# A change to a kernel

A Trainium2 kernel in raw Bass. Each change is traced through the code before it is run; then its result is given, and at the end why.

## The inputs

From the reference program:

~~~python
D_MODEL = 1024
BATCH = 1
SEQ = 1024
DEPTH = 1
MEM_LEN = 256
HEAD_DIM = 64
MIX_WIDTH = D_MODEL
DA_WIDTH = MIX_WIDTH // 2
SB_WIDTH = MIX_WIDTH - DA_WIDTH
DA_HEADS = DA_WIDTH // (2 * HEAD_DIM)
DA_V = 2 * HEAD_DIM
SB_HEADS = SB_WIDTH // HEAD_DIM
DA_Q_COLS = DA_HEADS * 2 * HEAD_DIM
DA_K_COLS = DA_HEADS * 2 * HEAD_DIM
DA_V_COLS = DA_HEADS * DA_V
SB_COLS = SB_HEADS * HEAD_DIM
IN_COLS = DA_Q_COLS + DA_K_COLS + DA_V_COLS + 3 * SB_COLS
ROT_DIM = HEAD_DIM // 4
ROPE_THETA = 500000.0
X_HEADS = 4
X_HEAD_DIM = D_MODEL // X_HEADS
D_FF = 4 * D_MODEL
Q_BLOCK = 128
EPS = 1e-6
MIX_WIDTH_2 = D_MODEL
ATTN_WIDTH = MIX_WIDTH_2 // 2
ATTN_Q_HEADS = ATTN_WIDTH // HEAD_DIM
ATTN_KV_HEADS = 2
KV_WIDTH = ATTN_KV_HEADS * HEAD_DIM
WINDOW = 128
ATTN_BLOCK = 128
RWKV_WIDTH = MIX_WIDTH_2 // 4
RWKV_HEADS = RWKV_WIDTH // HEAD_DIM
DECAY_LORA = 64
ICLR_LORA = 64
RWKV_LN_EPS = 64e-5
GLA_VAL_WIDTH = MIX_WIDTH_2 // 4
GLA_HEADS = 4
GLA_KEY_WIDTH = GLA_VAL_WIDTH // 2
def setup_inputs(seed=0):
    out = dict(first_inputs(seed))
    for name, value in second_inputs(seed + 1).items():
        if name != "x":
            out[name + "_2"] = value
    return out
def setup_inputs(seed=0):
    import zlib
    import numpy as np
    out = dict(_drawn_inputs(seed))
    spreads = {}
    factors = {'lambda_k1': 3.172,
     'lambda_q2': 3.367,
     'g_subln': 4.938,
     'g_cross': 8.0,
     'g_mem': 8.0,
     'g_mlp': 3.213,
     'norm_post_2': 4.094,
     'attn_sinks_2': 8.0,
     'rwkv_mu_w_2': 8.0,
     'rwkv_mu_a_2': 3.406,
     'rwkv_w2_2': 2.9,
     'rwkv_a0_2': 7.812,
     'rwkv_k_k_2': 11.116,
     'rwkv_k_a_2': 4.223,
     'rwkv_ln_w_2': 5.723,
     'rwkv_ln_b_2': 36.663,
     'gla_gk_b_2': 4.56,
     'gla_norm_w_2': 7.051}
    for name, (base, spread) in spreads.items():
        noise = np.random.default_rng([zlib.crc32(name.encode()), seed]).standard_normal(out[name].shape)
        drawn = base * np.exp(spread * noise) if base else spread * noise
        out[name] = __import__('jax').numpy.asarray(drawn.astype(out[name].dtype))
    for name, factor in factors.items():
        out[name] = (out[name] * factor).astype(out[name].dtype)
    return out
~~~

## The kernel

This version passes the check below. Parts that the changes do not touch are left out, as marked.

~~~python
import concourse.bass as bass
from concourse import mybir
from concourse.alu_op_type import AluOpType as ALU
from contextlib import ExitStack
import numpy as np
P = 128
D = 1024
T = 1024
KC = D // P
NT = T // P
HALF = 512
MEM = 256
EPS = 1e-6
# ... lines 14 to 17 left out
PAD = 8
# ... lines 19 to 83 left out
def program(nc, xT_d, memT_d, pos_d, vec_d, const_d, bias_d, lora_d, w_d, out_d):
    F = mybir.dt.float32
# ... lines 86 to 91 left out
    with ctx:
        def sb(name, shape, dt=F):
            return ctx.enter_context(nc.sbuf_tensor(name, shape, dt))
        def with_rounded(name, shape):
            n = 4 * int(np.prod(shape[1:]))
            t = ctx.enter_context(nc.sbuf_tensor(name, shape, F, align_bytes=64))
            at = nc.sbuf_base - n
            return t, nc.alloc_sbuf_tensor_at(name + "_r", shape, R, offset=at)
        sems = {}
        def S(name):
            if name not in sems:
                sems[name] = ctx.enter_context(nc.semaphore(name))
            return sems[name]
        PS = ctx.enter_context(nc.psum_tensor("PS", [P, 8 * HALF], F))
        def bank(b, n=1):
            return PS[:, b * HALF:(b + n) * HALF]
# ... lines 108 to 130 left out
        arena, arena_r = arena_t[:, :], arena_rt[:, :]
        def U(k, lo=0, hi=T):
# ... lines 133 to 141 left out
        def product(pe, out, a, b, start, stop):
            first = pe.matmul(out, a[0], b[0], start=start, stop=False)
            pe.matmul(out, a[0], b[1], start=False, stop=False)
            return first, pe.matmul(out, a[1], b[0], start=False, stop=stop)
        def high(e, out, x):
            return e.activation(out, x, ACT.Copy)
        def low(e, out, x, hi_part):
            return e.tensor_tensor(out, x, hi_part.bitcast(F), ALU.subtract)
# ... lines 150 to 159 left out
        UNIT_MAIN = 3 * UNITS
        LATER = w_d.shape[0] - 2 * UNIT_MAIN
        KV_ELSEWHERE = 5
# ... lines 163 to 167 left out
        def split_panel(pool, m, raw, came, place, taken=False):
            if not taken:
                out, src = panel_high(pool, raw, came, place)
                pool.tensor_tensor(out, src, cst("ones")[:, 0:1].broadcast_to([P, D]), ALU.mult).then_inc(S("w_high"), 1)
            pool.wait_ge(S("w_high"), m + 1)
            low(pool, w_lo[:, place, :], w_raw[:, raw, :], w_hi[:, place, :]).then_inc(S("w_split"), 1)
# ... lines 174 to 180 left out
        def take_mlp_panel(act, g, p):
            act.wait_ge(S("weight_free"), 16 * g + (UNIT_MAIN + 40 + p + CREDIT))
            out, src = panel_high(act, p % 2, 8 * g + (UNIT_MAIN - KV_ELSEWHERE + 20 + p // 2), p % 2)
            high(act, out, src).then_inc(S("w_high"), 1)
        def take_panel(act, n):
            act.wait_ge(S("weight_free"), UNIT_MAIN + n + CREDIT)
            out, src = panel_high(act, n % 2, n // 2 + (UNIT_MAIN - KV_ELSEWHERE), n % 2)
            high(act, out, src).then_inc(S("w_high"), 1)
# ... lines 189 to 191 left out
        NB = 6 * HALF
        NATURAL = [(k, h) for k in range(KC) for h in range(2)]
# ... lines 194 to 202 left out
        NORM_ROOTS = {"mix": [0, 1], "mem": [0], "x": [0, 1], "mlp": [0, 1], "fin": [0, 1], "fin1": [0, 1], "post": [0, 1]}
# ... lines 204 to 210 left out
        def norm_square(act, n, k, h, src, scale=1.0):
            act.activation(norm_sq[n](k)[:, norm_cols(n, h)], src, ACT.Square, scale=scale).then_inc(S("norm_sq_ready"), 1)
# ... lines 213 to 219 left out
        def norm_pe(pe, n, h):
# ... lines 221 to 227 left out
            at = 4 * HALF if n == "fin" else NB
# ... lines 229 to 237 left out
        def mix_add(dve, k):
            dve.wait_ge(S("norm_sq_ready"), norm_at(NORM_SQUARES, "mix", (k, 0)))
            if k > MIX_SUM + 1:
                dve.wait_ge(S("norm_added"), norm_at(NORM_ADDS, "mix", (k - 1, 0)))
            c, sq = norm_cols("mix", 0), norm_sq["mix"]
            dve.tensor_tensor(sq(MIX_SUM)[:, c], sq(MIX_SUM)[:, c], sq(k)[:, c], ALU.add).then_inc(S("norm_added"), 1)
        def mix_sum_pe(pe):
            c = norm_cols("mix", 0)
            for k in range(MIX_SUM + 1):
                if k < MIX_SUM:
                    pe.wait_ge(S("norm_sq_ready"), norm_at(NORM_SQUARES, "mix", (k, 0)))
                else:
                    pe.wait_ge(S("norm_added"), norm_at(NORM_ADDS, "mix", (KC - 1, 0)))
                m = pe.matmul(PS[:, NB + c.start:NB + c.stop], cst("ones"), norm_sq["mix"](k)[:, c], start=(k == 0), stop=(k == MIX_SUM))
            m.then_inc(S("norm_summed"), 1)
        def norm_root(act, n, h, rs):
            c = norm_cols(n, h)
            at = norm_at(NORM_ROOTS, n, h)
            act.wait_ge(S("norm_summed"), at)
            o = (4 * HALF if n == "fin" else NB) + c.start
            act.activation(rs[:, c], PS[:, o:o + c.stop - c.start], ACT.Ln, bias=cst("eps2" if n == "fin" else "eps"),
                           scale=1.0 / (D * EPS) if n == "fin1" else 1.0 / D)\
               .then_inc(S("norm_log"), 1)
            act.wait_ge(S("norm_log"), at)
            act.activation(rs[:, c], rs[:, c], ACT.Exp, scale=-0.5).then_inc(S("norm_rstd"), 1)
        def norm_ready(n, h):
# ... lines 264 to 270 stand in the diff
        def split_ready(n, pieces=None):
            return S("split_low"), split_from(n) + (SPLIT_PIECES[n] if pieces is None else pieces)
        def wait_split(pe, n, h):
            return lambda k: pe.wait_ge(*split_ready(n, KC * h + k + 1))
        def split_cols(n, h):
            return (0, MEM) if n == "mem" else (h * HALF, (h + 1) * HALF)
        def split_act(act, n, h, src, hi_place, ready, ks=range(KC), shift=None):
            lo, hi = split_cols(n, h)
            for k in ks:
                for sem, v in ready(k):
                    act.wait_ge(sem, v)
                if shift is None:
                    high(act, hi_place(k, lo, hi), src(k, lo, hi)).then_inc(S("split_high"), 1)
                else:
                    act.activation(hi_place(k, lo, hi), src(k, lo, hi), ACT.Identity, bias=shift(k)).then_inc(S("split_high"), 1)
        def split_dve(dve, n, h, src, hi_place, lo_place, norm=None, shift=None, ks=range(KC + 1)):
            lo, hi = split_cols(n, h)
            for k in ks:
                if norm is not None and k < KC:
# ... lines 290 to 292 left out
                    dve.scalar_tensor_tensor(src(k, lo, hi), source(k, lo, hi), gain(k), rs[:, lo:hi], ALU.mult, ALU.mult)\
                       .then_inc(S("norm_out"), 1)
                if k >= 1:
                    dve.wait_ge(S("split_high"), split_from(n) + KC * h + k)
                    hi_part = hi_place(k - 1, lo, hi)
                    if shift is None:
                        low(dve, lo_place(k - 1, lo, hi), src(k - 1, lo, hi), hi_part).then_inc(S("split_low"), 1)
                    else:
                        dve.scalar_tensor_tensor(lo_place(k - 1, lo, hi), src(k - 1, lo, hi), shift(k - 1), hi_part.bitcast(F),
                                                 ALU.add, ALU.subtract).then_inc(S("split_low"), 1)
# ... lines 303 to 358 left out
        ar = Arena()
# ... lines 360 to 379 left out
        N_DA = 4
# ... lines 381 to 407 left out
        def y1_act(act, n):
# ... lines 409 to 417 left out
            high(act, in_u(k, lo, hi), yT[:, k, lo:hi]).then_inc(S("split_high"), 1)
        def y1_dve(dve, n):
            k, lo, hi = Y1[n]
            dve.wait_ge(S("split_high"), split_from("y1") + n + 1)
            low(dve, in_y(k, lo, hi), yT[:, k, lo:hi], in_u(k, lo, hi)).then_inc(S("split_low"), 1)
        def y1_ready(pe, h):
            return lambda k: pe.wait_ge(*split_ready("y1", k + 1 + (h if k == KC - 1 else 0)))
# ... lines 425 to 436 left out
        def wo_pe(pe, q):
# ... lines 438 to 444 left out
            chunk_product(pe, g, bank(q % 4), u_y1, h, ready=y1_ready(pe, h) if q < 2 else None, order=range(0 if p < 2 else 4, KC),
                          free=first, at=0 if p < 2 else 4 * x - 4).then_inc(S("gemm_mm"), 1)
# ... lines 447 to 464 left out
        def chunk_pe(pe, c, part=None):
# ... lines 466 to 488 left out
            else:
# ... lines 490 to 493 left out
                if w == 0 and what == "q":
                    def ready(k):
                        if h == 0:
                            norm_pe_chunk(pe, "mix", 1, k)
                        wait_split(pe, "mix", h)(k)
# ... lines 499 to 501 left out
        def chunk_act(act, c):
# ... lines 503 to 506 left out
            b, cols = bank(n % 2), slice(h % 2 * HALF, (h % 2 + 1) * HALF)
# ... lines 508 to 522 left out
            if what == "o" and h == 1:
                act.wait_ge(*chunk_done(c))
                act.activation(osq, osq, ACT.Exp, scale=-0.5).then_inc(S("orstd_ready"), 1)
        def ada_dve(dve, i, x):
# ... lines 527 to 533 left out
            for y, half in enumerate((4 * P, 2 * P)):
                dve.wait_ge(S("ada_part"), 3 * n + y + 1)
                dve.tensor_tensor(w[:, :half], w[:, :half], w[:, half:2 * half], ALU.add).then_inc(S("ada_part"), 1)
# ... lines 537 to 547 left out
        def turn_tiles(pe, b, src, n=4):
# ... lines 549 to 603 left out
        def da_copy_turned(act, g, rds):
            for rd in rds:
                n = min(4, g % NT + 1 - 4 * rd) * P
                act.wait_ge(S("tr_ready"), turned(g, rd))
                act.activation(wgtT[:, 4 * P * rd:4 * P * rd + n], bank(6)[:, :n], ACT.Copy).then_inc(S("tr_copied"), 1)
        def da_take_o(act, i, h):
# ... lines 610 to 612 left out
            act.activation(oT[:, h * HALF:(h + 1) * HALF], bank(7), ACT.Copy).then_inc(S("o_evac"), 1)
# ... lines 614 to 664 left out
        ar = Arena()
        ar.at = at_da - 2 * T
# ... lines 667 to 684 left out
        def sb_scores(pe, g):
            w, s = N_DA + g // SB_N, g % SB_N
            t, lo, n, cols = sb_item(g)
# ... lines 688 to 703 left out
        def sb_turn(pe, g, rd):
            t, lo, n, cols = sb_item(g)
# ... lines 706 to 715 left out
        def sb_values(pe, g):
            w = N_DA + g // SB_N
            t, lo, n, cols = sb_item(g)
# ... lines 719 to 752 left out
        def sb_weights(act, g, rd):
            t, lo, n, cols = sb_item(g)
# ... lines 755 to 760 left out
        def sb_take_o(act, g):
# ... lines 762 to 765 left out
            act.activation(yT[:, w, t // 4 * HALF:(t // 4 + 1) * HALF], bank(7), ACT.Copy).then_inc(S("sb_o"), 1)
        def sb_act(act, g):
# ... lines 768 to 774 left out
            if g < SB_ALL:
                act.wait_ge(S("sb_abs"), g + 1)
                act.activation(sb_cols(ab, g), sb_cols(ab, g), ACT.Exp, scale=-1.0).then_inc(S("sb_exp"), 1)
# ... lines 778 to 798 left out
        def sb_dve(dve, g):
            if g < SB_ALL:
                j, s = divmod(g, SB_N)
                t, lo, n, cols = sb_item(g)
# ... lines 803 to 813 left out
                dve.tensor_tensor(sb_cols(Eb, g), sb_z(g), sb_cols(sp, g), ALU.subtract).then_inc(S("sb_e"), 1)
            if g < SB_ALL:
# ... lines 816 to 819 left out
                at = {(j, s): (N_DA + j, x) for j in range(3) for x, s in enumerate((2, 3, 5) if j == 0 else (1, 3, 5))}
                at.update({(2, 9): (UNITS - 1, 0), (2, 10): (UNITS - 1, 1), (3, 1): (UNITS - 1, 2)})
                for n in Y1_AT.get((j, s), ()):
                    y1_dve(dve, n)
                if (j, s) in at:
                    ada_dve(dve, *at[j, s])
# ... lines 826 to 834 left out
        ar = Arena()
        mraw = ar.take(KC * MEM).rearrange("p (k t) -> p k t", k=KC)
        mT = ar.take(KC * MEM).rearrange("p (k t) -> p k t", k=KC)
        mem_split_high, mem_split_low = (in_(arena_r[:, x * KC * MEM:(x + 1) * KC * MEM].rearrange("p (k t) -> p k t", k=KC))
                                         for x in range(2))
        mem_split = pair(mem_split_high, mem_split_low)
        m_rs, x_rs = ar.take(MEM), pos_f
        KcT = ar.take(KC * MEM).rearrange("p (k t) -> p k t", k=KC)
        Vc = ar.take(2 * D).rearrange("p (t f) -> p t f", t=2)
        VcT = arena[:, ar.at:ar.at + KC * MEM].rearrange("p (k t) -> p k t", k=KC)
        qcT = ar.take(KC * T).rearrange("p (k t) -> p k t", k=KC)
# ... lines 846 to 869 stand in the diff
        def kv_raw(n):
            if n >= 10 and n < 16:
                return qcT[:, n - 8, :], S("v_raw" + str((n - 10) // 2)), 32
            if n < 8 and n % 4 >= 2:
                return Vc[:, n % 2, :], S("k_raw" + str(n % 2)), 16 * (n // 4 + 1)
            return w_raw[:, n % 2, :], w_in[n % 2], 16 * (UNIT_MAIN + 4 + [0, 1, 4, 5, 8, 9, 16].index(n) // 2) + 16
        def kv_high(act, n):
# ... lines 877 to 879 left out
            high(act, w_hi[:, n % 2, :], raw).then_inc(S("w_high"), 1)
        def kv_low(dve, n):
            dve.wait_ge(S("w_high"), KV_AT + n + 1)
            low(dve, w_lo[:, n % 2, :], kv_raw(n)[0], w_hi[:, n % 2, :]).then_inc(S("w_split"), 1)
        def kv_pe(pe, n):
            panel_in(pe, KV_AT + n)
            pe.wait_ge(S("kv_evac"), n + 1)
            chunk_product(pe, KV_AT + n, bank(n % 4), mem_split, 0, MEM, ready=wait_split(pe, "mem", 0) if n == 0 else None)\
                .then_inc(S("gemm_mm"), 1)
        X_BESIDE = dict([(n, 1) for n in range(2, 16)] + [(16, 2)])
        def x_beside(n):
            done = sum(X_BESIDE.get(x, 0) for x in range(n))
            return [divmod(i, KC) for i in range(done, done + X_BESIDE.get(n, 0))]
        XQ_BANKS = (6, 7)
        XQ_AT = UNIT_MAIN + 24
        def xq_pe(pe, q):
            piece_pe(pe, "xq", XQ_AT, NATURAL, q, pair(in_u, in_y), ready=wait_split(pe, "x", q) if q < 2 else None, banks=XQ_BANKS)
# ... lines 897 to 903 stand in the diff
        def y2_fill(i, s):
            return range(3) if (i, s) == (2, 4) else range(3 * s + 3, 3 * s + 6) if i == 3 and s < 3 else ()
        XO_BANKS = (6, 7)
        def xo_early(pe, s):
            q, part = divmod(s - 1, 2)
            if part == 0 and q == 0:
                panel_in(pe, UNIT_MAIN + 32)
            xo_part(pe, q, range(3 * part, 3 * part + 3), part == 0 and q == 0)
        def xo_part(pe, q, ks, free=False):
            for k in ks:
                y2_ready(pe, q)(k)
                f, m = product(pe, bank(XO_BANKS[q]), W(UNIT_MAIN + 32, k), pair(in_u, in_y)(k, q * HALF, (q + 1) * HALF), k == 0, k == KC - 1)
# ... lines 916 to 921 stand in the diff
                piece_done(act, "xq", 15)
            act.wait_ge(S("x_o_evac"), 4 * (k // 2) + 2 * h + k % 2 + 1)
# ... lines 924 to 934 stand in the diff
            if i == 3 and 1 <= s <= 4:
                xo_early(pe, s)
        def x_pe(pe, i):
            pe.wait_ge(S("xq_evac"), 4 * i + 4 + len(XQ_BANKS))
# ... lines 939 to 944 stand in the diff
                        pe.wait_ge(S("x_exp"), 8 * i + 2 * s - 2)
# ... lines 946 to 953 stand in the diff
                if 1 <= s <= 4:
                    t = s - 1
                    if 4 * i + t >= 2:
                        pe.wait_ge(S("x_tlow"), 4 * i + t - 1)
                    pe.wait_ge(S("x_probs"), 8 * i + 2 * t + 2)
                    for kt in range(2):
                        for q in range(2):
                            m = pe.transpose(bank(2 + t % 2)[:, (2 * kt + q) * P:(2 * kt + q + 1) * P],
                                             Px[:, t % 2, q, kt * P:(kt + 1) * P], cst("ident"))
                    m.then_inc(S("x_turned"), 1)
                if s == 4:
                    x_beside_pe(pe, i, s)
# ... lines 966 to 987 stand in the diff
                    if 4 * i + s >= 2:
                        act.wait_ge(S("x_turned"), 4 * i + s - 1)
                    act.wait_ge(S("x_nmax"), 4 * i + s + 1)
                    for q in range(2):
# ... lines 992 to 1004 stand in the diff
                    for n in y2_fill(i, s):
                        y2_act(act, n)
# ... lines 1007 to 1014 stand in the diff
                    dve.tensor_copy(qcT[:, 2 * i + dc, h * HALF:(h + 1) * HALF], bank(4 + dc)).then_inc(S("x_o_evac"), 1)
            for s in range(6):
                if s < 4:
# ... lines 1018 to 1027 stand in the diff
                    t = s - 1
                    dve.wait_ge(S("x_exp"), 8 * i + 2 * t + 2)
                    dve.reciprocal(er[:, 2 * t:2 * t + 2], el[:, 2 * t:2 * t + 2]).then_inc(S("x_recip"), 1)
                    dve.wait_ge(S("x_recip"), 4 * i + t + 1)
                    for q in range(2):
                        dve.tensor_scalar(Px[:, t % 2, q, :], Px[:, t % 2, q, :], er[:, 2 * t + q:2 * t + q + 1], None,
                                          ALU.mult).then_inc(S("x_probs"), 1)
# ... lines 1035 to 1045 stand in the diff
        ar = Arena()
        ul = ar.take(KC * T).rearrange("p (k t) -> p k t", k=KC)
        hid = ar.take(KC * T).rearrange("p (k t) -> p k t", k=KC)
        rl = [t[:, x * HALF:(x + 1) * HALF] for t in (ar.take(T), pos_f) for x in range(2)]
        ul_r = arena_r[:, 0:KC * T].rearrange("p (k t) -> p k t", k=KC)
        hid_r = arena_r[:, KC * T:2 * KC * T].rearrange("p (k t) -> p k t", k=KC)
        f_rs = arena[:, 2 * KC * T:2 * KC * T + T]
        norm_sq["mlp"] = norm_sq["post"] = lambda k: hid[:, k, :]
# ... lines 1054 to 1057 left out
        def down_pieces(g):
            return DOWN_LAST if isinstance(g, int) and g == 3 else NATURAL
        def mlp_pe(pe, g, inside={}, after={}):
            pieces = FIRST_BY_HALF + [(KC + p, h) for p, h in down_pieces(g)]
            for q in range(32):
# ... lines 1063 to 1070 left out
                if isinstance(g, int) and g == 0 and p < 2:
                    ready = wait_split(pe, "mlp", h)
                if q in (16, 17):
                    ready = lambda k, h=h: pe.wait_ge(S("hid_split"), 16 * g + FIRST_BY_HALF.index((k, h)) + 1)
# ... lines 1075 to 1079 left out
        def mlp_act(act, g):
            for q in range(17):
# ... lines 1082 to 1088 left out
                if q >= 1:
                    c, h = FIRST_BY_HALF[q - 1]
                    cols = slice(h * HALF, (h + 1) * HALF)
                    act.wait_ge(S("hid_ready"), 16 * g + q)
                    high(act, y_r[:, c, cols], hid[:, c, cols]).then_inc(S("hid_high"), 1)
            for p in () if isinstance(g, int) and g == 3 else range(10, 18):
                take_mlp_panel(act, g, p)
        def mlp_dve(dve, g):
            for q in range(17):
# ... lines 1098 to 1101 left out
                if q >= 1:
                    c, h = FIRST_BY_HALF[q - 1]
                    cols = slice(h * HALF, (h + 1) * HALF)
                    dve.wait_ge(S("hid_high"), 16 * g + q)
                    low(dve, hid_r[:, c, cols], hid[:, c, cols], y_r[:, c, cols]).then_inc(S("hid_split"), 1)
# ... lines 1107 to 1116 left out
        def p2_pe(pe, q, ks=range(KC)):
# ... lines 1118 to 1124 left out
            for k in ks:
                if p < 2:
                    wait_split(pe, "u2", h)(k)
# ... lines 1128 to 1132 left out
        ar = Arena()
# ... lines 1134 to 1147 left out
        def p2_act(act, q):
            p, h = P2_PIECES[q]
            act.wait_ge(S("p2_mm"), q + 1)
            b, cols = bank(P2_BANK[q]), slice(h * HALF, (h + 1) * HALF)
            func, scale = ACT.Copy, 1.0
            if p < 4:
                dst, scale = aq[:, p, cols], 0.125
# ... lines 1155 to 1158 left out
            elif p == 6:
                dst, scale = gq[:, cols], 32 ** -0.5
# ... lines 1161 to 1174 left out
            act.activation(dst, b, func, scale=scale).then_inc(S("p2_evac"), 1)
# ... lines 1176 to 1191 left out
        def swa_pe(pe):
# ... lines 1193 to 1197 left out
            for s in range(19):
                if s < 16:
# ... lines 1200 to 1202 left out
                    for c in range(2):
                        for par in range(2):
                            r = slice(64 * par, 64 * par + 64)
                            src = ak if par == g else akx
# ... lines 1207 to 1234 left out
        def swa_act(act):
            act.wait_ge(S("v_turned"), V_WINDOW)
            act.activation(av.rearrange("p t f -> p (t f)"), bank(4, 2), ACT.Copy).then_inc(S("v_copied"), 1)
            for s in range(19):
                for q in swa_ends(s):
                    p2_act(act, q)
                if 2 <= s <= 17:
# ... lines 1242 to 1246 left out
                    act.activation(pTw[:, lo // P:2, :, :].rearrange("p k h q -> p (k h q)"), bank(4 + lo // P, 2 - lo // P),
                                   ACT.Copy).then_inc(S("sw_tcopied"), 1)
# ... lines 1249 to 1255 left out
        def swa_dve(dve):
# ... lines 1257 to 1262 left out
            low(dve, gl_lo, g_lora, gl_hi).then_inc(S("small_low"), 1)
# ... lines 1264 to 1289 left out
        ar = Arena()
        ar.at = at_g
# ... lines 1292 to 1305 left out
        def gla_pe(pe, pieces):
# ... lines 1307 to 1327 left out
            for l in range(LEVELS):
# ... lines 1329 to 1333 left out
                for half in range(2):
                    if 2 * l + half >= 1:
                        pe.wait_ge(S("gl_taken"), 4 * (2 * l + half))
# ... lines 1337 to 1377 left out
        def gla_act(act, pieces):
            act.wait_ge(S("v_turned"), V_LINEAR)
            for x in range(2):
                for h in range(2):
                    act.activation(gv[:, 4 * h:4 * h + 4, x * P:(x + 1) * P], bank(4 + 2 * x + h).rearrange("p (t f) -> p t f", t=4),
                                   ACT.Copy).then_inc(S("v_copied"), 1)
            act.wait_ge(S("gl_down"), 1)
            act.activation(gt, PS[0:16, 0:T], ACT.Copy).then_inc(S("gl_down_taken"), 1)
# ... lines 1386 to 1391 left out
            act.activation(gtmp, gtmp, ACT.Exp, scale=-1.0).then_inc(S("gl_soft"), 1)
# ... lines 1393 to 1396 left out
            for l in range(1, LEVELS + 1):
                if l < LEVELS:
                    act.wait_ge(S("gl_diff"), l)
                    act.activation(lv[:, l % 2, :], lv[:, l % 2, :], ACT.Exp, scale=1.0 / 16).then_inc(S("gl_exp"), 1)
# ... lines 1401 to 1404 left out
            act.activation(g_k, g_k, ACT.Exp, scale=1.0 / 16).then_inc(S("gl_end_exp"), 1)
            act.activation(g_q, gb, ACT.Exp, scale=1.0 / 16).then_inc(S("gl_end_exp"), 1)
            act.activation(elast.unsqueeze(2), last_of, ACT.Exp, scale=1.0 / 16).then_inc(S("gl_end_exp"), 1)
# ... lines 1408 to 1410 left out
            act.activation(gkt, bank(4, 2).rearrange("p (c f) -> p c f", c=CH), ACT.Copy).then_inc(S("gl_kt_taken"), 1)
# ... lines 1412 to 1418 left out
            for hp in range(2):
# ... lines 1420 to 1424 left out
                act.activation(gsq[:, hp, :], bank(4, 2), ACT.Ln, bias=cst("eps5"), scale=1.0 / 64).then_inc(S("gl_log"), 1)
                act.wait_ge(S("gl_log"), hp + 1)
                act.activation(gsq[:, hp, :], gsq[:, hp, :], ACT.Exp, scale=-0.5).then_inc(S("gl_rstd"), 1)
            for q in pieces[-1][1:]:
                p2_act(act, q)
        def gla_dve(dve, pieces):
# ... lines 1431 to 1435 left out
            dve.scalar_tensor_tensor(gy, gy, 0.0, gtmp, ALU.min, ALU.subtract).then_inc(S("gl_lin"), 1)
# ... lines 1437 to 1441 left out
            def diff(l):
# ... lines 1443 to 1449 left out
                dve.tensor_tensor(d4[:, :, 0, :], ref, b4[:, :, 0, :], ALU.subtract).then_inc(S("gl_diff"), 1)
# ... lines 1451 to 1458 left out
            for l in range(LEVELS):
                if 1 <= l < LEVELS - 1:
                    diff(l + 1)
                for half in range(2):
                    if half == 1 and l + 1 < LEVELS:
                        times_qk(l + 1)
                    dve.wait_ge(S("gl_prod"), 2 * l + half + 1)
                    for h in range(4):
                        dst = gA[:, h, 4 * half:4 * half + 4, :]
                        src = bank(h).rearrange("p (c t) -> p c t", c=4)
# ... lines 1469 to 1560 left out
        def at(n):
# ... lines 1562 to 1565 left out
        class Pair:
            def __init__(self, p, hf):
# ... lines 1568 to 1591 left out
                cols = slice(PAD + hf * HALF, PAD + (hf + 1) * HALF)
                self.r, self.k, self.v = rkv[:, p, cols], rkv[:, 2 + p, cols], rkv[:, 4 + p, cols]
            def bank(self, b, n=1):
                return bank(4 * self.p + b, n)
# ... lines 1596 to 1658 left out
        def half(x):
# ... lines 1660 to 1676 left out
        def rw_sums_pe(pe, hf):
# ... lines 1678 to 1684 left out
            for x in pair_at[hf]:
# ... lines 1686 to 1691 left out
                cols, tc = slice(x.p * P, (x.p + 1) * P), slice(hf * HALF, (hf + 1) * HALF)
# ... lines 1693 to 1784 left out
        def rw_pe(pe, hf):
# ... lines 1786 to 1805 left out
            def output_sums(x, n):
                if n == "y_sum":
# ... lines 1808 to 1812 left out
                    src = x.y
                else:
                    w("act", "y_sq", x)
                    src = x.ysq
# ... lines 1817 to 2134 left out
        def y3_act(act, n):
# ... lines 2136 to 2138 left out
            high(act, in_h(k, lo, hi), yT[:, k, lo:hi]).then_inc(S("split_high"), 1)
        def y3_dve(dve, n):
            k, lo, hi = Y3[n]
            dve.wait_ge(S("split_high"), split_from("y3") + n + 1)
            low(dve, in_y(k, lo, hi), yT[:, k, lo:hi], in_h(k, lo, hi)).then_inc(S("split_low"), 1)
        def y3_ready(pe, h):
            return lambda k: pe.wait_ge(*split_ready("y3", max(n for n in range(len(Y3)) if Y3[n][0] == k and Y3[n][1] <= h * HALF) + 1))
# ... lines 2146 to 2152 left out
        def _(sync):
# ... lines 2154 to 2158 left out
            def load_wo(n):
                at = 2 * UNIT_MAIN
                if 3 <= n < 5:
                    load_panel(at + n - 3, n % 2)
                else:
                    p, half = at + 2 + 2 * (n % 5), slice(n // 5 * HALF, (n // 5 + 1) * HALF)
                    sync.dma_start(w_raw[:, n % 2, :].rearrange("p (o n) -> p o n", o=2), w_d[p:p + 2, :, half].rearrange("o p n -> p o n"))                        .then_inc(w_in[n % 2], 16)
# ... lines 2166 to 2212 left out
        def _(dve):
# ... lines 2214 to 2226 left out
            mix = (in_(hT), lambda k: vcol("g_mix", k), n_rs, "mix")
# ... lines 2228 to 2235 left out
            dve.tensor_scalar(turns, turns, 12582912.0, None, ALU.subtract).then_inc(S("ang_step"), 1)
# ... lines 2237 to 2246 left out
            dve.tensor_tensor(lamt[:, 4:5], lamt[:, 3:4], lamt[:, 2:3], ALU.subtract).then_inc(S("lam_a"), 1)
            dve.wait_ge(S("lam_a"), 2)
            dve.tensor_scalar(lamt[:, 5:6], lamt[:, 4:5], LAM_INIT, None, ALU.subtract).then_inc(S("lam_a"), 1)
# ... lines 2250 to 2260 left out
            for k in range(1, KC):
                norm_add(dve, "mem", k, 0)
            def add_wo(q):
                piece_add(dve, "wo", NATURAL, q)
                if q >= 3:
                    norm_add(dve, "x", *NATURAL[q - 1])
            for q in range(8):
                add_wo(q)
            split_dve(dve, "mem", 0, in_(mT), mem_split_high, mem_split_low, (in_(mraw), lambda k: vcol("g_mem", k), m_rs, "mem"))
# ... lines 2270 to 2274 left out
            dve.sem_inc(S("kv_evac"), 4)
            norm_add(dve, "x", *NATURAL[15])
            kv_low(dve, 1)
            for n in range(17):
                if n < 15:
                    kv_low(dve, n + 2)
                for h, k in x_beside(n):
# ... lines 2282 to 2287 stand in the diff
            for n in range(12, 16):
                y2_dve(dve, n)
            def add_xo(q):
                piece_add(dve, "xo", LAST_BY_HALF, q)
                if q >= 12:
                    dve.wait_ge(S("xo_evac"), q + 5)
                    dve.sem_inc(S("dn_evac"), 1)
            def sum_mlp(q):
                k, h = LAST_BY_HALF[q]
                if k > 0 and not summed_late("mlp", k, h):
                    norm_add(dve, "mlp", k, h)
            mlp_norm = (in_(hT), lambda k: vcol("g_mlp", k), f_rs, "mlp")
# ... lines 2300 to 2304 left out
            split_dve(dve, "mlp", 0, in_(ul), in_u, in_(ul_r), mlp_norm, ks=range(2))
            add_xo(14)
            split_dve(dve, "mlp", 0, in_(ul), in_u, in_(ul_r), mlp_norm, ks=range(2, 5))
            add_xo(15)
            split_dve(dve, "mlp", 0, in_(ul), in_u, in_(ul_r), mlp_norm, ks=range(5, KC + 1))
            split_dve(dve, "mlp", 1, in_(ul), in_u, in_(ul_r), mlp_norm)
# ... lines 2311 to 2334 left out
            u2 = (in_(uT[:, :, PAD:]), in_h, in_u, pre, lambda k: ada[:, k:k + 1])
# ... lines 2336 to 2420 left out
        def _(act):
# ... lines 2422 to 2445 left out
            for c in FIRST_CHUNKS:
# ... lines 2447 to 2449 left out
                if c == ("r", 0, 3):
                    act.wait_ge(S("ang_ready"), 1)
                    act.activation(sinT, ang, ACT.Sin).then_inc(S("ang_ready"), 1)
                    act.activation(cosT, posf, ACT.Sin, bias=cst("half_pi"), scale=-1.0).then_inc(S("ang_ready"), 1)
# ... lines 2454 to 2474 left out
            norm_root(act, "mem", 0, m_rs)
            split_act(act, "mem", 0, in_(mT), mem_split_high, lambda k: [norm_out("mem", k, 0)])
# ... lines 2477 to 2482 left out
            for n in range(16):
# ... lines 2484 to 2486 left out
                act.activation((KcT if n < 8 else VcT)[:, n % 8, :], bank(n % 4)[:, :MEM], ACT.Copy).then_inc(S("kv_evac"), 1)
                if n in (1, 4):
                    norm_root(act, "x", n // 4, x_rs)
                    if n == 4:
                        act.wait_ge(*norm_ready("x", 1))
                        act.sem_inc(S("xq_evac"), len(XQ_BANKS))
                for h, k in x_beside(n):
                    x_split(h, [k])
            for h, k in x_beside(16):
# ... lines 2496 to 2506 stand in the diff
                y2_act(act, n)
            def mlp_square(q):
                k, h = LAST_BY_HALF[q]
                act.wait_ge(S("xo_evac"), q + 5)
                norm_square(act, "mlp", k, h, hT[:, k, h * HALF:(h + 1) * HALF])
            def mlp_split(h, ks):
                split_act(act, "mlp", h, in_(ul), in_u, lambda k: [norm_out("mlp", k, h)], ks)
            for q in range(14):
                mlp_square(q)
            norm_root(act, "mlp", 0, f_rs)
# ... lines 2517 to 2523 left out
            norm_root(act, "mlp", 1, f_rs)
# ... lines 2525 to 2529 left out
            def fin_square(q):
                k, h = LAST_BY_HALF[q]
                src = hT[:, k, h * HALF:(h + 1) * HALF]
# ... lines 2533 to 2538 left out
                else:
                    c = slice(h * HALF, (h + 1) * HALF)
                    act.dma_start(park_d[:, k, c], src).then_inc(S("park_mid" if h == 0 else "park_late"), 16)
# ... lines 2542 to 2578 left out
            high(act, gl_hi, g_lora).then_inc(S("small_high"), 1)
# ... lines 2580 to 2607 left out
            for q in range(16):
# ... lines 2609 to 2611 left out
                act.activation(Z[:, k, h * HALF:(h + 1) * HALF], bank(q % 4), ACT.Copy).then_inc(S("out2_evac"), 1)
# ... lines 2613 to 2616 left out
        def _(pe):
# ... lines 2618 to 2644 left out
            pe.wait_ge(S("kv_evac"), 20)
# ... lines 2646 to 2760 left out
~~~

## The check

Each version is built for the chip and then run in the instruction-level simulator with its race detector on. The run must end, and the outputs must be finite and agree with the reference within bounds. A version can fail by a data race, a semaphore race, a deadlock, NaN or inf, wrong values, a read of memory that it has not written, or a refusal by the build. The simulator fills memory that was never written with NaN and refuses most reads of bytes that still belong to an earlier tile.

## Change 1, to the kernel above

~~~diff
--- before.py
+++ after.py
@@ -264,7 +264,7 @@
             return S("norm_rstd"), norm_at(NORM_ROOTS, n, h)
         def norm_out(n, k, h):
             return S("norm_out"), norm_at(NORM_OUT, n, (k, h))
-        SPLIT_PIECES = {"mix": 2 * KC, "y1": KC + 1, "mem": KC, "x": 2 * KC, "xv": KC, "y2": 2 * KC, "mlp": 2 * KC, "u2": 2 * KC, "y3": 10}
+        SPLIT_PIECES = {"mix": 2 * KC, "y1": KC + 1, "mem": KC, "x": 2 * KC, "y2": 4 * KC, "mlp": 2 * KC, "u2": 2 * KC, "y3": 10}
         def split_from(n):
             names = list(SPLIT_PIECES)
             return sum(SPLIT_PIECES[x] for x in names[:names.index(n)])
@@ -846,24 +846,46 @@
         norm_sq["x"] = lambda k: qcT[:, k, :]
         norm_sq["mem"] = lambda k: KcT[:, k, :]
         Px = pos_f.rearrange("p (b q t) -> p b q t", b=2, q=2)
-        pT, pT_low = (arena_r[:, 2 * T * x:2 * T * x + 2 * T].rearrange("p (t q) -> p t q", t=2) for x in range(2))
-        V_AT = [MEM * n + ar.at for n in range(3)] + [2 * KC * MEM]
-        assert V_AT[2] + MEM <= 17472
-        Vc_low = arena_r[:, 2 * KC * MEM + MEM + KC * MEM:2 * KC * MEM + MEM + KC * MEM + 2 * D].rearrange("p (t f) -> p t f", t=2)
-        def v_high(i, kt):
-            o = V_AT[2 * (i % 2) + kt]
-            return arena_r[:, o:o + MEM]
-        def v_act(act, i):
-            if i == 0:
+        pT, pT_low = (arena_r[:, T * x:T * x + T].rearrange("p (b t q) -> p b t q", b=2, t=2) for x in range(2))
+        q_low = arena_r[:, 2 * T:4 * T].rearrange("p (n t) -> p n t", n=4)
+        assert ar.at + 3 * MEM <= 17472
+        K_AT, V_AT = [ar.at, ar.at + MEM], [ar.at + 2 * MEM, 2 * KC * MEM]
+        kv_low_at = 2 * KC * MEM + MEM
+        Kc_low = arena_r[:, kv_low_at:kv_low_at + KC * MEM].rearrange("p (k t) -> p k t", k=KC)
+        Vc_low = arena_r[:, kv_low_at + KC * MEM:kv_low_at + KC * MEM + 2 * D].rearrange("p (t f) -> p t f", t=2)
+        qc_high = arena_r[:, kv_low_at + KC * MEM + 2 * D:kv_low_at + KC * MEM + 2 * D + KC * T].rearrange("p (k t) -> p k t", k=KC)
+        def kv_part(i, what, x):
+            if what == "k":
+                return KcT[:, 2 * i + x, :], arena_r[:, K_AT[x]:K_AT[x] + MEM], Kc_low[:, 2 * i + x, :]
+            c = slice(i * MEM, (i + 1) * MEM)
+            return Vc[:, x, c], arena_r[:, V_AT[x]:V_AT[x] + MEM], Vc_low[:, x, c]
+        def kv_split_at(i, what):
+            return 4 * i + (0 if what == "k" else 2 if i < 3 else 5)
+        def kv_split_act(act, i, what):
+            if what == "k" and i > 0:
+                act.wait_ge(S("x_scores"), 4 * i)
+            if what == "k" and i == 0:
+                act.wait_ge(S("kv_evac"), 20)
+            if what == "v" and i > 0:
+                act.wait_ge(S("x_o_mm"), 4 * i)
+            if what == "v" and i == 0:
                 act.wait_ge(S("v_copied"), 4)
-            if i >= 2:
-                act.wait_ge(S("x_o_mm"), 4 * i - 4)
-            for kt in range(2):
-                high(act, v_high(i, kt), Vc[:, kt, i * MEM:(i + 1) * MEM]).then_inc(S("split_high"), 1)
-        def v_dve(dve, i):
-            for kt in range(2):
-                dve.wait_ge(S("split_high"), split_from("xv") + 2 * i + kt + 1)
-                low(dve, Vc_low[:, kt, i * MEM:(i + 1) * MEM], Vc[:, kt, i * MEM:(i + 1) * MEM], v_high(i, kt)).then_inc(S("split_low"), 1)
+            for x in range(2):
+                src, hi_part, lo_part = kv_part(i, what, x)
+                high(act, hi_part, src).then_inc(S("split_high"), 1)
+        def kv_split_dve(dve, i, what):
+            for x in range(2):
+                src, hi_part, lo_part = kv_part(i, what, x)
+                dve.wait_ge(S("split_high"), split_from("y2") + kv_split_at(i, what) + x + 1)
+                low(dve, lo_part, src, hi_part).then_inc(S("split_low"), 1)
+        def q_low_of(p, h):
+            i, c = divmod(p, 2)
+            return q_low[:, 2 * c + h if i % 2 == 0 else c + 2 * h, :]
+        def xq_dve(dve, q):
+            p, h = NATURAL[q]
+            dve.wait_ge(S("xq_high"), q + 1)
+            dve.scalar_tensor_tensor(q_low_of(p, h), bank(XQ_BANKS[q % 2]), 1.0 / 16, qc_high[:, p, h * HALF:(h + 1) * HALF].bitcast(F),
+                                     ALU.mult, ALU.subtract).then_inc(S("xq_evac"), 1)
         def dyn(t, k, n, lo=0, hi=None):
             return t[:, bass.ds(k, n), lo:hi]
         KV_AT = UNIT_MAIN + 8
@@ -897,7 +919,7 @@
         def xq_act(act, q):
             p, h = NATURAL[q]
             piece_done(act, "xq", q)
-            act.activation(qcT[:, p, h * HALF:(h + 1) * HALF], bank(XQ_BANKS[q % 2]), ACT.Copy, scale=1.0 / 16).then_inc(S("xq_evac"), 1)
+            act.activation(qc_high[:, p, h * HALF:(h + 1) * HALF], bank(XQ_BANKS[q % 2]), ACT.Copy, scale=1.0 / 16).then_inc(S("xq_high"), 1)
         def x_fill(i, s):
             return 4 * i + 3 + s if i < 3 and 1 <= s <= 4 else None
         Y2 = [(k, h) for h in range(2) for k in range(6)] + [(6, 0), (7, 0), (6, 1), (7, 1)]
@@ -916,6 +938,8 @@
                 if k == 0 and free:
                     f.then_inc(S("weight_free"), 1)
             return m
+        def y2_at(n):
+            return n + (14 if n < 3 else 16)
         def y2_act(act, n):
             k, h = Y2[n]
             if n == 0:
@@ -924,11 +948,11 @@
             high(act, in_u(k, h * HALF, (h + 1) * HALF), qcT[:, k, h * HALF:(h + 1) * HALF]).then_inc(S("split_high"), 1)
         def y2_dve(dve, n):
             k, h = Y2[n]
-            dve.wait_ge(S("split_high"), split_from("y2") + n + 1)
+            dve.wait_ge(S("split_high"), split_from("y2") + y2_at(n) + 1)
             low(dve, in_y(k, h * HALF, (h + 1) * HALF), qcT[:, k, h * HALF:(h + 1) * HALF], in_u(k, h * HALF, (h + 1) * HALF))\
                 .then_inc(S("split_low"), 1)
         def y2_ready(pe, h):
-            return lambda k: pe.wait_ge(*split_ready("y2", max(Y2.index((j, h)) for j in range(k + 1)) + 1))
+            return lambda k: pe.wait_ge(*split_ready("y2", y2_at(max(Y2.index((j, h)) for j in range(k + 1))) + 1))
         def x_beside_pe(pe, i, s):
             if x_fill(i, s) is not None:
                 xq_pe(pe, x_fill(i, s))
@@ -939,6 +963,7 @@
             if i == 0:
                 pe.wait_ge(S("kv_evac"), 20)
                 pe.wait_ge(S("v_copied"), 4)
+            pe.wait_ge(*split_ready("y2", kv_split_at(i, "k") + 2))
             for s in range(6):
                 if s < 4:
                     if 4 * i + s >= 2:
@@ -946,8 +971,9 @@
                     for q in range(2):
                         lo = (2 * s + q) * P
                         for c in range(2):
-                            m = pe.matmul(bank(s % 2)[:, q * MEM:(q + 1) * MEM], qcT[:, 2 * i + c, lo:lo + P], KcT[:, 2 * i + c, :],
-                                          start=(c == 0), stop=(c == 1))
+                            f, m = product(pe, bank(s % 2)[:, q * MEM:(q + 1) * MEM],
+                                           (qc_high[:, 2 * i + c, lo:lo + P], q_low_of(2 * i + c, s // 2)[:, lo % HALF:lo % HALF + P]),
+                                           kv_part(i, "k", c)[1:], c == 0, c == 1)
                     m.then_inc(S("x_scores"), 1)
                 if s < 4:
                     x_beside_pe(pe, i, s)
@@ -966,22 +992,22 @@
                 if s in (3, 5):
                     h = s // 4
                     pe.wait_ge(S("x_tlow"), 4 * i + 2 * h + 2)
-                    pe.wait_ge(*split_ready("xv", 2 * i + 2))
+                    pe.wait_ge(*split_ready("y2", kv_split_at(i, "v") + 2))
                     if 2 * i + h >= 1:
                         pe.wait_ge(S("x_o_evac"), 4 * i + 2 * h)
                     for dc in range(2):
                         for kt in range(2):
                             c = i * MEM + dc * P
-                            half = slice(h * HALF, (h + 1) * HALF)
-                            f, m = product(pe, bank(4 + dc), (v_high(i, kt)[:, dc * P:(dc + 1) * P], Vc_low[:, kt, c:c + P]),
-                                           (pT[:, kt, half], pT_low[:, kt, half]), kt == 0, kt == 1)
+                            f, m = product(pe, bank(4 + dc).rearrange("p (b q) -> p b q", b=2),
+                                           (kv_part(i, "v", kt)[1][:, dc * P:(dc + 1) * P], Vc_low[:, kt, c:c + P]),
+                                           (pT[:, :, kt, :], pT_low[:, :, kt, :]), kt == 0, kt == 1)
                         m.then_inc(S("x_o_mm"), 1)
         def x_act(act, i):
             def turned(t):
                 act.wait_ge(S("x_turned"), 4 * i + t + 1)
-                if i >= 1:
-                    act.wait_ge(S("x_o_mm"), 4 * i - 2 + t // 2 * 2)
-                act.activation(pT[:, :, t * MEM:(t + 1) * MEM], bank(2 + t % 2).rearrange("p (k q) -> p k q", k=2),
+                if 4 * i + t >= 2:
+                    act.wait_ge(S("x_o_mm"), 4 * i + t // 2 * 2)
+                act.activation(pT[:, t % 2], bank(2 + t % 2).rearrange("p (k q) -> p k q", k=2),
                                ACT.Copy).then_inc(S("x_tcopied"), 1)
             for s in range(5):
                 if s < 4:
@@ -992,13 +1018,15 @@
                         act.activation(Px[:, s % 2, q, :], bank(s % 2)[:, q * MEM:(q + 1) * MEM], ACT.Exp,
                                        bias=nm[:, 2 * s + q:2 * s + q + 1], accum_out=el[:, 2 * s + q:2 * s + q + 1])\
                            .then_inc(S("x_exp"), 1)
+                if s == 0:
+                    kv_split_act(act, i, "v")
                 if i == 3:
                     for n in y2_fill(i, s):
                         y2_act(act, n)
                 if s >= 1:
                     turned(s - 1)
-                if s == 1 and i < 3:
-                    v_act(act, i + 1)
+                if s == 4 and i < 3:
+                    kv_split_act(act, i + 1, "k")
                 if x_fill(i, s) is not None:
                     xq_act(act, x_fill(i, s))
                 if i < 3:
@@ -1007,8 +1035,7 @@
         def x_dve(dve, i):
             def turned_low(t):
                 dve.wait_ge(S("x_tcopied"), 4 * i + t + 1)
-                cols = slice(t * MEM, (t + 1) * MEM)
-                low(dve, pT_low[:, :, cols], bank(2 + t % 2).rearrange("p (k q) -> p k q", k=2), pT[:, :, cols]).then_inc(S("x_tlow"), 1)
+                low(dve, pT_low[:, t % 2], bank(2 + t % 2).rearrange("p (k q) -> p k q", k=2), pT[:, t % 2]).then_inc(S("x_tlow"), 1)
             def take_o(h):
                 for dc in range(2):
                     dve.wait_ge(S("x_o_mm"), 4 * i + 2 * h + dc + 1)
@@ -1018,10 +1045,8 @@
                     dve.wait_ge(S("x_scores"), 4 * i + s + 1)
                     dve.reduce_max(nm[:, 2 * s:2 * s + 2], bank(s % 2).rearrange("p (q t) -> p q t", q=2), AX,
                                    negate=True).then_inc(S("x_nmax"), 1)
-                if s == 0 and i == 0:
-                    v_dve(dve, 0)
-                if s == 2 and i < 3:
-                    v_dve(dve, i + 1)
+                if s == 0:
+                    kv_split_dve(dve, i, "v")
                 if s in (2, 3):
                     turned_low(s - 2)
                 if 1 <= s <= 4:
@@ -1035,11 +1060,16 @@
                 if s < 4:
                     for n in y2_fill(i, s):
                         y2_dve(dve, n)
+                    if x_fill(i, s) is not None:
+                        xq_dve(dve, x_fill(i, s))
                 if s == 4:
                     turned_low(2)
                     take_o(0)
                 if s == 5:
                     turned_low(3)
+                    if i < 3:
+                        kv_split_dve(dve, i + 1, "k")
+                        xq_dve(dve, x_fill(i, 4))
                     for n in y2_fill(i, 4):
                         y2_dve(dve, n)
                     take_o(1)
@@ -2282,6 +2312,10 @@
                     split_dve(dve, "x", h, in_(yT), in_u, in_y, (in_(hT), lambda k: vcol("g_cross", k), x_rs, "x"),
                               ks=[k] if k < KC - 1 else [k, KC])
             for i in range(4):
+                if i == 0:
+                    kv_split_dve(dve, 0, "k")
+                    for q in range(4):
+                        xq_dve(dve, q)
                 x_dve(dve, i)
             dve.wait_ge(S("x_o_evac"), 16)
             dve.sem_inc(S("xo_evac"), 4)
@@ -2496,11 +2530,11 @@
                 x_split(h, [k])
             act.wait_ge(S("v_turned"), V_MEM)
             xq_act(act, 0)
+            kv_split_act(act, 0, "k")
             for b in range(4):
                 act.activation(Vc[:, b // 2, b % 2 * HALF:(b % 2 + 1) * HALF], bank(2 + b), ACT.Copy).then_inc(S("v_copied"), 1)
             for q in range(1, 4):
                 xq_act(act, q)
-            v_act(act, 0)
             for i in range(4):
                 x_act(act, i)
             for n in range(12, 16):
~~~

### Trace

1. Hunks in order.
- `SPLIT_PIECES`: "xv" goes and "y2" grows to 32 counts. The total is 8 higher, so later bases move.
- Arena: `pT` and `pT_low` shrink to T words each, shaped [b, t, q]. New are `q_low`, `K_AT`, `V_AT`, `Kc_low`, `qc_high`, `kv_split_act`, `kv_split_dve`, `q_low_of`, `xq_dve`.
- `xq_act` writes `qc_high` and increments `xq_high`. `xq_evac` now comes from `xq_dve`.
- `y2_at` shifts the y2 counts.
- `x_pe` waits for the K split, forms scores by `product`, and reads all of `pT` for the values.
- `x_act`: new `x_o_mm` wait, V split at s=0, next K split at s=4.
- `x_dve`: the matching low parts, plus `xq_dve`.
- Main bodies: first K split and four `xq_dve` calls; `v_act(act, 0)` goes.

2. Layout in words. `mraw` is 0..2048, `mT` 2048..4096, `m_rs` 4096..4352, `KcT` 4352..6400, `Vc` 6400..8448, `qcT` 8448..16640. The sum `ar.at + 3*MEM` is 17408, within 17472. With `kv_low_at` = 4352, `Kc_low` lies on `KcT`, `Vc_low` on `Vc`, and `qc_high` on `qcT`. `pT` is 0..1024, `pT_low` 1024..2048, and `q_low` 2048..4096, the bytes of `mem_split_low`. `VcT` shares the start of `qcT`, rows 0 and 1. Nothing grows.

3. Split counts, ACT order relative to `split_from("y2")`: K0 1-2, V0 3-4, K1 5-6, V1 7-8, K2 9-10, V2 11-12, K3 13-14 (i=2, s=4), y2 n=0..2 15-17, V3 18-19, y2 n=3 at 20, up to n=15 at 32. `kv_split_at(3,"v")` = 17, so its waits are 18 and 19. `y2_at(3)+1` = 20. On DVE at i=2, s=5 the K3 split precedes `y2_fill(i, 4)`, and V3 follows at i=3, s=0. Both orders match the formulas.

4. Is `q_low` written while `kv_pe` reads `mem_split_low`? `xq_dve(0)` follows `kv_split_dve(dve, 0, "k")`, which waits for highs issued after `act.wait_ge(S("kv_evac"), 20)`. That count covers all 16 kv products, which closes it.

5. Ring of `q_low`. Slots for i=0: (p0,h0)=0, (p0,h1)=1, (p1,h0)=2, (p1,h1)=3. For i=1: (p2,h0)=0, (p2,h1)=2, (p3,h0)=1, (p3,h1)=3. `x_fill(0,s)` gives q=4..7 at s=1..4.
- q=4 writes slot 0, read by scores s=0,1 of i=0. DVE has waited for `x_scores` ≥ 2 at s=1.
- q=5 at s=2 writes slot 2, an h0 slot, free as well.
- q=6 at s=3 writes slot 1, read by s=2,3. DVE has waited for `x_scores` ≥ 4.
- For i=1: q=8 writes slot 0 and q=9 slot 1 (h0 readers), q=10 slot 2 at s=3, q=11 slot 3.

The swapped mapping exists for this purpose and holds for i=2, which repeats i=0.

6. `xq_evac` counts. `x_pe` waits for 4i+4+2. The 2 comes from ACT's `sem_inc`, issued before any `xq_act`, so it precedes every DVE increment through `xq_high`. Six is reached after q=3. Bank 6 or 7 is read by ACT, then by DVE after `xq_high`, so the reads are serial. The bank-reuse wait inside `piece_pe` is left out.

7. Deadlock at the start? `xq_act(1..3)` need `xq_pe(1..3)`, and q=2 needs `xq_dve(0)`. DVE reaches it after the K0 lows, whose highs ACT issues right after `xq_act(0)`. No cycle forms. At i=0, s=0 DVE waits for the V0 highs, which follow ACT's exps, which need only `x_nmax`, already incremented. `xq_dve(4)` at s=1 needs `xq_act(4)`, which follows `turned(0)`. That needs `x_turned` ≥ 1, which needs `x_probs` ≥ 2, issued earlier in the same DVE step. PE issues `xq_pe(4)` before the transposes. At s=5 DVE runs `turned_low(3)`, then K(i+1), then q=4i+7. ACT issues these at s=4 after `turned(3)`, whose wait `x_o_mm` ≥ 4i+2 is met at PE s=3. All of it resolves.

8. `pT` ring. `turned(t)` writes slot t%2. For t=2,3 the readers are the h=0 products, count 4i+2. For t=0,1 they are the prior h=1 products, count 4i. The wait `4 * i + t // 2 * 2` matches. At i=0, t<2, `pT` overwrites `mem_split_high` after `kv_evac` 20. `pT_low` follows through `x_tcopied`. Columns: slot b holds queries t·256 onward, kt major from the transposes, so output (b q) is the half h in order. The moving size is 512, one bank.

9. K and V high slots. `K_AT` has one pair, rewritten after `x_scores` ≥ 4i, which is all scores of i-1. PE ran those after the K lows. The V pair is rewritten after `x_o_mm` ≥ 4i. `V_AT[1]` is `m_rs`, dead since the mem split. The lows overwrite only their own rows or columns, after the matching high. V0 waits for `v_copied` ≥ 4 on ACT, covering its own writes.

10. `take_o` writes `qcT[2i+dc]` half h over `qc_high`. It waits for `x_o_mm`, whose products required `x_tlow` ≥ 4i+2h+2, a chain back to scores s=2h+1. `qc_high` rows 2..7 also held raw V panels, read by `kv_low` earlier and covered by `kv_evac` 20. `xq_act(0)` follows `v_turned`, so `VcT` is consumed.

11. Score accumulation. In bank s%2 the group q=0 ends before q=1 starts, six matmuls each, one `start`. The Trainium skill, "PSUM — Partial Sum Buffer", states that a first matmul clears bits, not data, so finished q=0 sums survive. Matmuls complete in program order by the same page, so the increment on the last one suffices.

12. `y2_act(0)` overwrites `in_u`, read by the xq products, after `piece_done(act, "xq", 15)`. It reads `qcT` row 0 after `x_o_evac`. At i=2, s=4 it comes after `xq_act(15)`, unchanged.

13. Names. `kv_split_act(0,"k")` reads `KcT`, written under that name. Bytes alternate between `arena` and `arena_r`: `qc_high` is written through `arena_r` and read through it, and `qcT` is rewritten by `take_o` before y2 reads it. `xq_dve` has one PSUM input, one SBUF input and an immediate, legal on VectorE. Scores use rounded-type operands on both sides. The low part is bank/16 minus the high part, exact scaling.

14. Removed waits. `v_act`'s `x_o_mm` ≥ 4i-4 becomes 4i with the single slot pair. `xq_act` no longer releases the bank; DVE does so after both reads. `nm` and `el` reuse is unchanged in order.

15. Weighing. Counts, rings and waits all close. The riskiest new access is the `q_low` overwrite by `xq_dve` at s=3, closed by `dve.wait_ge(S("x_scores"), 4 * i + s + 1)`. The remaining risk sits in left-out lines of `piece_pe`. The forecast is a pass.

Verdict before the run: it passes the check (chance of passing: 77 in 100).

### Result

The version passed the check.

## Why change 1 passed

A near version read memory that it had not written, or went out of bounds:

~~~text
RuntimeError: Attempt to read data for sbuf tensor arena (id: 20) accessed memory that's potentially conflicting with
  - arena_r_52 (line 99, 
~~~

From that version to this one:

~~~diff
--- before.py
+++ after.py
@@ -885,5 +885,5 @@
             p, h = NATURAL[q]
             dve.wait_ge(S("xq_high"), q + 1)
-            dve.scalar_tensor_tensor(q_low_of(p, h), bank(XQ_BANKS[q % 2]), 1.0 / 16, qcT[:, p, h * HALF:(h + 1) * HALF],
+            dve.scalar_tensor_tensor(q_low_of(p, h), bank(XQ_BANKS[q % 2]), 1.0 / 16, qc_high[:, p, h * HALF:(h + 1) * HALF].bitcast(F),
                                      ALU.mult, ALU.subtract).then_inc(S("xq_evac"), 1)
         def dyn(t, k, n, lo=0, hi=None):
~~~

The change moves the write of the scaled queries from `qcT` to `qc_high`. With the arena counted from 0, both cover words 8448..16640, but under two tensors: `with_rounded` allocates `name + "_r"` at the same offset. `qc_high` is cut from `arena_r`; `qcT` comes from `ar.take`, likely the `arena` of the message.

The deciding rule comes from the message and the check: most reads are refused when the bytes were last written under another tensor.

The near version's `xq_dve` read `qcT[:, p, h * HALF:(h + 1) * HALF]` after `xq_act` had written those words as `qc_high`. Hence a read of `arena` "potentially conflicting with" `arena_r_52`. The message, cut off as printed, names no instruction, but the versions differ in that operand alone. The passing line reads `qc_high[:, p, h * HALF:(h + 1) * HALF].bitcast(F)`, the tensor that wrote, after `dve.wait_ge(S("xq_high"), q + 1)`.

Reads of `qcT` remain in `y2_act` and `y2_dve`. They hold because `take_o` first rewrites that half row as `qcT`, and `y2_act` waits on `x_o_evac`.

Both operands address the same bytes, so the near version would likely compute the same values on a chip; not run.

The trace in hindsight. One step is false in a detail: step 1 lists `V_AT` as new, but the name stands in the old code, and the change cuts it from four offsets to two. Step 13 decided it: "`qc_high` is written through `arena_r` and read through it". Step 15 ranked the `q_low` overwrite as riskiest; its closing wait is right, but the near version broke on the name of the `xq_dve` operand. Recounts agree: 17408 against 17472, split counts 1 to 32, `xq_evac` at 6 after q=3. Step 2 assumed that `Arena` starts at 0, steps 6 and 7 rested on the left-out bank wait in `piece_pe`, and step 10 on the left-out increments of `v_turned`. The pass settles these for the simulator only; the chip is not run.

To carry over. When a change moves a write from one tensor to another that aliases the same SBUF bytes, as from `qcT` to `qc_high`, list every later read of those bytes and check that each uses the tensor of the last write, with a bitcast where the type differs.
